# Gated delta-rule and pooling mixer block with convolutional GELU feed-forward layer

A Trainium2 kernel in Tile, and a series of changes to it. Each change is traced through the code, then its result is given.

The kernel runs one transformer block on 256 tokens: a mixer that joins a gated delta rule to windowed averages, an output projection, a gated feed-forward layer with a short convolution, and a last normalisation. All large weights are listed in `srcs`; `begin` loads each chunk on the sync queue and splits it into a rounded high part and a low remainder, and `weights()` hands the chunks out strictly in list order to its callers. Within the mixer, the closures in `later` are run at `c == 1` of the next `gemm_a`, the last one by the `while later` loop before `mix` closes, and the generator `gdn` advances by one yield per `side()` call until `drain()` finishes it. The pools `cpool`, `big` and `wpool` stay open throughout, whereas `mix` is closed before `ffn` is opened. Tile adds the semaphores that order the engines over each tile and frees a slot after its tile's last access.

## The inputs

The reference program's inputs, by name, type and shape:

~~~text
x: float32 [1, 256, 2048]
norm_mix_w: float32 [1, 2048]
w_in: float32 [1, 2048, 14368]
conv_qkv_w: float32 [1, 4, 6144]
a_log: float32 [1, 16]
dt_bias: float32 [1, 16]
gdn_norm_w: float32 [1, 128]
pool_w: float32 [1, 4, 512, 512]
pool_scale: float32 [1, 2048]
w_out: float32 [1, 2048, 2048]
norm_ffn_w: float32 [1, 2048]
w_up: float32 [1, 2048, 11264]
conv_ffn_w: float32 [1, 3, 5632]
conv_ffn_b: float32 [1, 5632]
w_down: float32 [1, 5632, 2048]
norm_final_w: float32 [2048]
~~~

## The kernel

This version passes the check below.

~~~python
from contextlib import ExitStack
import concourse.bass as bass
import concourse.tile as tile
from concourse import bass_utils, mybir
from concourse._compat import with_exitstack
F32 = mybir.dt.float32
F32R = mybir.dt.float32r
I32 = mybir.dt.int32
AF = mybir.ActivationFunctionType
ALU = mybir.AluOpType
P = 128
S = 256
D = 2048
NH = 16
KD = D // P
DFF = 5632
KF = DFF // P
EPS = 1e-6
WINDOWS = (2, 4, 8, 16)
PAD = 16
NB = 128 + PAD + 128
C_Q, C_K, C_V, C_Z = 0, 2048, 4096, 6144
C_B, C_P, C_GA, C_GB = 8192, 8224, 10272, 12320
B0 = 32
NR = P // B0
AHEAD = 2
WAIT = 5
@with_exitstack
def kernel_body(
    ctx: ExitStack,
    tc: tile.TileContext,
    x: bass.AP,
    norm_mix_w: bass.AP,
    w_in: bass.AP,
    conv_qkv_w: bass.AP,
    a_log: bass.AP,
    dt_bias: bass.AP,
    gdn_norm_w: bass.AP,
    pool_w: bass.AP,
    pool_scale: bass.AP,
    w_out: bass.AP,
    norm_ffn_w: bass.AP,
    w_up: bass.AP,
    conv_ffn_w: bass.AP,
    conv_ffn_b: bass.AP,
    w_down: bass.AP,
    norm_final_w: bass.AP,
    out: bass.AP,
):
    nc = tc.nc
    mm = nc.tensor.matmul
    cpool = ctx.enter_context(tc.tile_pool(name="cpool", bufs=1))
    big = ctx.enter_context(tc.tile_pool(name="big", bufs=1))
    wpool = ctx.enter_context(tc.tile_pool(name="wpool", bufs=3))
    dpool = ctx.enter_context(tc.tile_pool(name="dram", bufs=2, space=bass.MemoryType.DRAM))
    psm = ctx.enter_context(tc.tile_pool(name="psm", bufs=2, space=bass.MemoryType.PSUM))
    psg = ctx.enter_context(tc.tile_pool(name="psg", bufs=4, space=bass.MemoryType.PSUM))
    cnt = [0]
    def nm(s):
        cnt[0] += 1
        return f"{s}_{cnt[0]}"
    def pg(shape=(P, 512)):
        return psg.tile(list(shape), F32, tag="g", name=nm("psg"))
    def cols(w, base, nk):
        return [w[c * 256 : (c + 1) * 256, base : base + 512].rearrange("(k p) f -> p k f", p=P)
                for c in range(nk // 2)]
    srcs = []
    for g in range(4):
        for base in (C_K, C_Q, C_V, C_P, C_GB):
            srcs += cols(w_in[0], base + 512 * g, KD)
            if g == 0 and base == C_K:
                srcs += [w_in[0, c * 1024 : (c + 1) * 1024, C_B : C_B + P].rearrange("(k p) f -> p k f", p=P)
                         for c in range(2)]
        srcs += cols(pool_w[0, g], 0, 4)
        for base in (C_Z, C_GA):
            srcs += cols(w_in[0], base + 512 * g, KD)
    for c in range(4):
        srcs += cols(w_out[0], 512 * c, KD)
    for c in range(DFF // 512):
        srcs += cols(w_up[0], 512 * c, KD) + cols(w_up[0], DFF + 512 * c, KD)
    down = [cols(w_down[0], 512 * c, KF) for c in range(4)]
    srcs += [down[c][kp] for kp in range(KF // 2) for c in range(4)]
    made = []
    taken = [0]
    def weights():
        begin(taken[0] + AHEAD + 1)
        taken[0] += 1
        return made[taken[0] - 1]
    def begin(n):
        while len(made) < min(len(srcs), n):
            src = srcs[len(made)]
            shape = list(src.shape)
            raw = wpool.tile(shape, F32, tag="raw", name=nm("raw"), bufs=4)
            nc.sync.dma_start(raw, src)
            hi = wpool.tile(shape, F32R, tag="whi", name=nm("whi"))
            nc.scalar.copy(hi, raw)
            if shape[1] == 8:
                lo = None
                nc.vector.tensor_tensor(hi[:, :, 32:64], raw[:, :, 0:32], hi[:, :, 0:32].bitcast(F32),
                                        op=ALU.subtract)
            else:
                lo = wpool.tile(shape, F32R, tag="wlo", name=nm("wlo"))
                nc.vector.tensor_tensor(lo, raw, hi.bitcast(F32), op=ALU.subtract)
            made.append((hi, lo))
    side_work = [iter(())]
    def side():
        next(side_work[0], None)
    def drain():
        for _ in side_work[0]:
            pass
    def pm():
        return psm.tile([P, 2, 512], F32, tag="m", name=nm("psm"))
    later = []
    def gemm_a(lh, ll, nk):
        ps = pm()
        for c in range(nk // 2):
            if c == 1:
                while later:
                    later.pop(0)()
            hi, lo = weights()
            for kk in range(2):
                k = 2 * c + kk
                for t in range(2):
                    mm(ps[:, t, :], lh(k, t), hi[:, kk, :], start=(k == 0), stop=False)
                    mm(ps[:, t, :], ll(k, t), hi[:, kk, :], start=False, stop=False)
                    mm(ps[:, t, :], lh(k, t), lo[:, kk, :], start=False, stop=(k == nk - 1))
                side()
        return ps
    banks = [0]
    def gemm_b(rhl, nk):
        banks[0] ^= 1
        if banks[0]:
            pair = [pm(), pm()]
            ps = [pair[f // 2][:, f % 2].rearrange("p (a s) -> p a s", a=2) for f in range(4)]
        else:
            ps = [pg([P, 2, S]) for f in range(4)]
        for c in range(nk // 2):
            hi, lo = weights()
            for f in range(4):
                fs = slice(f * P, (f + 1) * P)
                for kk in range(2):
                    k = 2 * c + kk
                    mm(ps[f], hi[:, kk, fs], rhl(k), start=(k == 0), stop=False, skip_group_check=True)
                    mm(ps[f][:, 1, :], lo[:, kk, fs], rhl(k)[:, 0, :], start=False, stop=(k == nk - 1),
                       skip_group_check=True)
        return ps
    def merged(ps, dst):
        for f in range(4):
            low_half = fp.tile([P, S], F32, tag="lh", bufs=3, name=nm("lh"))
            nc.scalar.copy(low_half, ps[f][:, 1, :])
            nc.vector.tensor_tensor(dst[:, f, :], ps[f][:, 0, :], low_half, op=ALU.add)
        return dst
    def turned(src):
        out = []
        for f2 in range(2):
            pt = pg([P, 2, S])
            for ff in range(2):
                f = 2 * f2 + ff
                for t in range(2):
                    nc.tensor.transpose(pt[:, ff, t * P : (t + 1) * P], src[:, t, f * P : (f + 1) * P], ident)
            out.append(pt)
        return out
    ones = cpool.tile([P, P], F32, name="ones")
    nc.gpsimd.memset(ones, 1.0)
    ident = cpool.tile([P, P], F32, name="ident")
    nc.gpsimd.affine_select(ident, ones, pattern=[[-1, P]], compare_op=ALU.is_equal, fill=0.0, base=0,
                            channel_multiplier=1)
    epsx = cpool.tile([P, 2], F32, name="epsx")
    nc.gpsimd.memset(epsx, -0.5)
    def mtile(i, shape, dt, name):
        return big.tile(shape, dt, tag=f"m{i}", name=name)
    mix = tc.tile_pool(name="mix", bufs=1)
    mp = mix.__enter__()
    nmrows = mp.tile([KD, P], F32, tag="w1", name="nmrows")
    nc.scalar.dma_start(nmrows, norm_mix_w[0].rearrange("(r p) -> r p", p=P))
    x0 = []
    for c in range(4):
        xc = mtile(c, [P, 2, 512], F32, f"x0_{c}")
        nc.sync.dma_start(xc, x[0, :, c * 512 : (c + 1) * 512].rearrange("(t p) d -> p t d", p=P))
        x0.append(xc)
        begin(2 * c + 2)
    nmw = cpool.tile([P, KD], F32, name="nmw")
    pv = pg()
    nc.tensor.transpose(pv[:, :KD], nmrows, ident[:KD, :KD])
    nc.vector.tensor_copy(nmw, pv[:, :KD])
    xhl = big.tile([P, KD, 2, S], F32R, tag="xhl", name="xhl")
    xhi, xlo = xhl[:, :, 0, :], xhl[:, :, 1, :]
    for k2 in range(KD // 2):
        pt = pg([P, 2, S])
        for kk in range(2):
            k = 2 * k2 + kk
            for t in range(2):
                nc.tensor.transpose(pt[:, kk, t * P : (t + 1) * P], x0[k // 4][:, t, (k % 4) * P : (k % 4 + 1) * P],
                                    ident)
        for kk in range(2):
            k = 2 * k2 + kk
            nc.scalar.activation(xhi[:, k, :], pt[:, kk, :], AF.Copy, scale=nmw[:, k : k + 1])
            nc.vector.scalar_tensor_tensor(xlo[:, k, :], pt[:, kk, :], nmw[:, k : k + 1], xhi[:, k, :].bitcast(F32),
                                           op0=ALU.mult, op1=ALU.subtract)
    def xh(k, t):
        return xhi[:, k, t * P : (t + 1) * P]
    def xl(k, t):
        return xlo[:, k, t * P : (t + 1) * P]
    ps_k0 = gemm_a(xh, xl, KD)
    NV = 16 + KF
    V_FFN, V_CB = 0, 16
    vrows = mp.tile([NV, P], F32, tag="th", name="vrows")
    for off, n, src in ((V_FFN, 16, norm_ffn_w), (V_CB, KF, conv_ffn_b)):
        nc.scalar.dma_start(vrows[off : off + n, :], src[0].rearrange("(r p) -> r p", p=P))
    cqrows = mp.tile([96, 2, P], F32, tag="cy", bufs=2, name="cqrows")
    nc.scalar.dma_start(cqrows, conv_qkv_w.rearrange("o j (r p) -> (o j r) p", p=P)
                        .rearrange("(a q) p -> q a p", a=2))
    cfrows = mp.tile([66, 2, P], F32, tag="cy", bufs=2, name="cfrows")
    nc.scalar.dma_start(cfrows, conv_ffn_w.rearrange("o j (r p) -> (o j r) p", p=P)
                        .rearrange("(a q) p -> q a p", a=2))
    alb = cpool.tile([P, NH], F32, name="alb")
    nc.scalar.dma_start(alb, a_log[0].partition_broadcast(P))
    dtb = cpool.tile([P, NH], F32, name="dtb")
    nc.scalar.dma_start(dtb, dt_bias[0].partition_broadcast(P))
    vec = cpool.tile([P, NV], F32, name="vec")
    pv = pg()
    nc.tensor.transpose(pv[:, :NV], vrows, ident[:NV, :NV])
    nc.vector.tensor_copy(vec, pv[:, :NV])
    cqw = cpool.tile([P, 192], F32, name="cqw")
    pv = pg()
    for a in range(2):
        nc.tensor.transpose(pv[:, a * 96 : (a + 1) * 96], cqrows[:, a, :], ident[:96, :96])
    nc.vector.tensor_scalar(cqw, pv[:, :192], 0.5, None, op0=ALU.mult)
    cfw = cpool.tile([P, 132], F32, name="cfw")
    pv = pg()
    for a in range(2):
        nc.tensor.transpose(pv[:, a * 66 : (a + 1) * 66], cfrows[:, a, :], ident[:66, :66])
    nc.vector.tensor_copy(cfw, pv[:, :132])
    def scales(g):
        psb = mp.tile([P, 512], F32, tag="psb", name=nm("psb"))
        nc.scalar.dma_start(psb, pool_scale[0, 512 * g : 512 * g + 512].partition_broadcast(P))
        nc.gpsimd.tensor_scalar(psb, psb, 0.5, None, op0=ALU.mult)
        return psb
    gwb = mp.tile([P, P], F32, name="gwb")
    nc.scalar.dma_start(gwb, gdn_norm_w[0].partition_broadcast(P))
    def rstd_rows(ssq, dst):
        ms = cpool.tile([P, 2], F32, name=nm("ms"))
        nc.vector.tensor_scalar(ms, ssq, 1.0 / D, EPS, op0=ALU.mult, op1=ALU.add)
        rs = cpool.tile([P, 2], F32, name=nm("rs"))
        nc.gpsimd.tensor_tensor(rs, ms, epsx, op=ALU.pow)
        if dst is None:
            return rs
        pr = pg()
        for t in range(2):
            dg = cpool.tile([P, P], F32, tag="diag", bufs=2, name=nm("diag"))
            nc.vector.tensor_scalar(dg, ident, rs[:, t : t + 1], None, op0=ALU.mult)
            mm(pr[:, t * P : (t + 1) * P], ones, dg, start=True, stop=True)
        nc.vector.tensor_copy(dst, pr[:, :S])
        return rs
    ssq4 = cpool.tile([P, 2, 4], F32, tag="ssq4", name="ssq4a")
    for c in range(4):
        for t in range(2):
            junk = cpool.tile([P, 512], F32, tag="sqj", name=nm("junk"))
            nc.scalar.activation(junk, x0[c][:, t, :], AF.Square, accum_out=ssq4[:, t, c : c + 1])
    ssq = cpool.tile([P, 2], F32, name="ssq")
    nc.vector.tensor_reduce(ssq, ssq4, axis=mybir.AxisListType.X, op=ALU.add)
    rs1 = rstd_rows(ssq, None)
    rsh = cpool.tile([P, 2], F32, name="rsh")
    nc.vector.tensor_scalar(rsh, rs1, 0.5, None, op0=ALU.mult)
    rsq = cpool.tile([P, 2], F32, name="rsq")
    nc.vector.tensor_scalar(rsq, rs1, 0.25, None, op0=ALU.mult)
    tri = mp.tile([P, P], F32, name="tri")
    nc.gpsimd.affine_select(tri, ones, pattern=[[1, P]], compare_op=ALU.is_ge, fill=0.0, base=0,
                            channel_multiplier=-1)
    low = mp.tile([P, P], F32, name="low")
    nc.gpsimd.affine_select(low, ones, pattern=[[-1, P]], compare_op=ALU.is_gt, fill=0.0, base=0,
                            channel_multiplier=1)
    onesr = mp.tile([P, P], F32R, name="onesr")
    nc.vector.tensor_copy(onesr, ones)
    lowr = mp.tile([P, P], F32R, name="lowr")
    nc.vector.tensor_copy(lowr, low)
    def same_block(b, name, tag):
        e = mp.tile([P, P // b, b], F32, tag=tag, name=name)
        o3 = ones.rearrange("p (n b) -> p n b", b=b)
        nc.gpsimd.affine_select(e, o3, pattern=[[-b, P // b], [0, b]], compare_op=ALU.is_ge, fill=0.0,
                                base=0, channel_multiplier=1)
        nc.gpsimd.affine_select(e, e, pattern=[[b, P // b], [0, b]], compare_op=ALU.is_ge, fill=0.0,
                                base=b - 1, channel_multiplier=-1)
        return e
    eb = same_block(B0, "eb", "eb")
    idb = mp.tile([P, 8, B0], F32, name="idb")
    for cq in range(4):
        pr = slice(32 * cq, 32 * cq + 32)
        nc.gpsimd.affine_select(idb[pr], ones[pr, 0:1].unsqueeze(2).to_broadcast([32, 8, B0]),
                                pattern=[[-1, 8], [1, B0]], compare_op=ALU.is_equal, fill=0.0, base=-8 * cq,
                                channel_multiplier=0)
    tio = mp.tile([P, PAD], F32, name="tio")
    nc.gpsimd.iota(tio, pattern=[[1, PAD]], base=1, channel_multiplier=0, allow_small_or_imprecise_dtypes=True)
    icnt = mp.tile([P, 4, PAD], F32, name="icnt")
    for g, w in enumerate(WINDOWS):
        nc.vector.tensor_scalar(icnt[:, g, :], tio, float(w), None, op0=ALU.min)
    nc.vector.reciprocal(icnt, icnt)
    id2 = mp.tile([64, 32], F32, name="id2")
    nc.vector.tensor_tensor(id2, ident[:64, 0:32], ident[:64, 32:64], op=ALU.add)
    pba = pg([P, 2, S])
    for c in range(2):
        hi, lo = weights()
        for kk in range(8):
            k = 8 * c + kk
            mm(pba, hi[:, kk, :], xhl[:, k], start=(k == 0), stop=(k == KD - 1))
    bat = mp.tile([64, 2, S], F32, tag="u", name="bat")
    nc.vector.tensor_copy(bat, pba[:64])
    pbt = pg([P, 2, 32])
    for t in range(2):
        for a in range(2):
            mm(pbt[:, t, :], bat[:, a, t * P : (t + 1) * P], id2, start=(a == 0), stop=(a == 1))
    bas = mp.tile([P, 2, 32], F32, name="bas")
    for t in range(2):
        nc.vector.tensor_scalar(bas[:, t, :], pbt[:, t, :], rs1[:, t : t + 1], None, op0=ALU.mult)
    beta = mp.tile([P, 2, NH], F32, name="beta")
    nc.scalar.activation(beta, bas[:, :, 0:NH], AF.Tanh, scale=0.5)
    nc.vector.tensor_scalar(beta, beta, 0.5, 0.5, op0=ALU.mult, op1=ALU.add)
    av = mp.tile([P, 2, NH], F32, name="av")
    nc.vector.tensor_tensor(av, bas[:, :, NH : 2 * NH], dtb.unsqueeze(1).to_broadcast([P, 2, NH]), op=ALU.add)
    na = mp.tile([P, 2, NH], F32, name="na")
    nc.vector.tensor_scalar(na, av, -1.0, None, op0=ALU.mult)
    nc.vector.tensor_tensor(na, na, av, op=ALU.min)
    uu = mp.tile([P, 2, NH], F32, name="uu")
    nc.scalar.activation(uu, na, AF.Exp)
    s1 = mp.tile([P, 2, NH], F32, name="s1")
    nc.vector.tensor_scalar(s1, uu, 2.0, None, op0=ALU.add)
    nc.vector.reciprocal(s1, s1)
    nc.vector.tensor_tensor(s1, s1, uu, op=ALU.mult)
    s2 = mp.tile([P, 2, NH], F32, name="s2")
    nc.vector.tensor_tensor(s2, s1, s1, op=ALU.mult)
    lp = mp.tile([P, 2, NH], F32, name="lp")
    nc.vector.tensor_scalar(lp, s2, 2.0 / 19.0, 2.0 / 17.0, op0=ALU.mult, op1=ALU.add)
    for n in (15, 13, 11, 9, 7, 5, 3, 1):
        nc.vector.tensor_tensor(lp, lp, s2, op=ALU.mult)
        nc.vector.tensor_scalar(lp, lp, 2.0 / n, None, op0=ALU.add)
    nc.vector.tensor_tensor(lp, lp, s1, op=ALU.mult)
    nc.vector.tensor_scalar(av, av, 0.0, None, op0=ALU.max)
    nc.vector.tensor_tensor(lp, lp, av, op=ALU.add)
    ea = mp.tile([P, NH], F32, name="ea")
    nc.scalar.activation(ea, alb, AF.Exp)
    nc.vector.tensor_scalar(ea, ea, -1.0, None, op0=ALU.mult)
    glog = mp.tile([P, 2, NH], F32, name="glog")
    nc.vector.tensor_tensor(glog, lp, ea.unsqueeze(1).to_broadcast([P, 2, NH]), op=ALU.mult)
    ghi = mp.tile([P, 2, NH], F32R, name="ghi")
    nc.vector.tensor_copy(ghi, glog)
    glo = mp.tile([P, 2, NH], F32, name="glo")
    nc.vector.tensor_tensor(glo, glog, ghi.bitcast(F32), op=ALU.subtract)
    psd = pg([P, NH])
    mm(psd, low, glog[:, 0, :], start=True, stop=True)
    tail = mp.tile([P, NH], F32, name="tail")
    nc.vector.tensor_copy(tail, psd)
    bands = mp.tile([P, 4, NB], F32, name="bands")
    for g, win in enumerate(WINDOWS):
        bd = bands[:, g, :]
        nc.gpsimd.memset(bd, 1.0 / win)
        nc.vector.tensor_copy(bd[:, 0:PAD], icnt[:, g, :])
        for cs in (slice(0, P + PAD), slice(P + PAD, NB)):
            b = bd[:, cs]
            n = cs.stop - cs.start
            nc.gpsimd.affine_select(b, b, pattern=[[1, n]], compare_op=ALU.is_ge, fill=0.0, base=0,
                                    channel_multiplier=-1)
            nc.gpsimd.affine_select(b, b, pattern=[[-1, n]], compare_op=ALU.is_ge, fill=0.0, base=win - 1,
                                    channel_multiplier=1)
            nc.vector.tensor_tensor(b[:, 0:P], b[:, 0:P], ident, op=ALU.subtract)
    half = mp.tile([P, 2, 1], F32, name="half")
    nc.gpsimd.memset(half, 0.5)
    mhi = []
    mlo = []
    SH = 3
    vrow = dpool.tile([4, SH + S, 512], F32, tag="vrow", bufs=1, name="vrow")
    zr = mp.tile([P, 2, 512], F32, tag="mv", name="zr")
    nc.vector.memset(zr[:SH, 0, :], 0.0)
    for g in range(4):
        nc.scalar.dma_start(vrow[g, 0:SH, :], zr[:SH, 0, :])
    def evict(ps, by=None):
        by = rs1 if by is None else by
        e = mp.tile([P, 2, 512], F32, tag="ev", bufs=1, name=nm("ev"))
        for t in range(2):
            nc.scalar.activation(e[:, t, :], ps[:, t, :], AF.Copy, scale=by[:, t : t + 1])
        return e
    def v_taps(g):
        taps = []
        for n, tag in enumerate(("sz", "yb")):
            tp = mp.tile([P, 2, 512], F32, tag=tag, name=nm("taps"))
            for i in range(2):
                nc.sync.dma_start(tp[:, i, :], conv_qkv_w[0, 2 * n + i, C_V + 512 * g : C_V + 512 * g + 512]
                                  .partition_broadcast(P))
                taps.append(tp[:, i, :].unsqueeze(1).to_broadcast([P, 2, 512]))
        taps_of[g] = taps
    taps_of = {}
    moved_of = {}
    def v_moved(e, g, vt):
        nc.vector.tensor_tensor(vt, e, taps_of[g][3], op=ALU.mult)
        moved_of[g] = []
        for j in (1, 2, 3):
            m = mp.tile([P, 2, 512], F32, name=nm("mv"), **(dict(tag="cy", bufs=2) if j < 3 else dict(tag="mv")))
            nc.sync.dma_start(m, vrow[g, SH - j : SH - j + S, :].rearrange("(t p) d -> p t d", p=P))
            moved_of[g].append(m)
    def v_conv(g, vt):
        vt = vt.rearrange("p t h d -> p t (h d)")
        for j, m in zip((2, 1, 0), moved_of[g]):
            nc.vector.tensor_tensor(m, m, taps_of[g][j], op=ALU.mult)
            nc.vector.tensor_tensor(vt, vt, m, op=ALU.add)
            yield
        th = mp.tile([P, 2, 512], F32, tag="th", name=nm("th"))
        nc.scalar.activation(th, vt, AF.Tanh)
        yield
        nc.vector.scalar_tensor_tensor(vt, th, 1.0, vt, op0=ALU.add, op1=ALU.mult)
        yield
    def conv_silu(e, kind, g, dst):
        pts = turned(e)
        y = mp.tile([P, 4, S], F32, tag="cy", bufs=2, name=nm("cy"))
        for f in range(4):
            r = kind * 16 + 4 * g + f
            gs = pts[f // 2][:, f % 2, :]
            def w(j):
                return cqw[:, j * 48 + r : j * 48 + r + 1]
            nc.scalar.activation(y[:, f, :], gs, AF.Copy, scale=w(3))
            for j in (2, 1, 0):
                s = 3 - j
                nc.vector.scalar_tensor_tensor(y[:, f, s:], gs[:, : S - s], w(j), y[:, f, s:],
                                               op0=ALU.mult, op1=ALU.add)
        th = mp.tile([P, 4, S], F32, tag="th", name=nm("th"))
        nc.scalar.activation(th, y, AF.Tanh)
        nc.vector.scalar_tensor_tensor(dst, th, 1.0, y, op0=ALU.add, op1=ALU.mult)
    def gdn(g, kq, vt, conv, res):
        ga0 = mp.tile([P, 4, 512], F32, tag="ga0", name=nm("ga0"))
        ga1 = mp.tile([P, 4, 256], F32, tag="ga1", name=nm("ga1"))
        ssk = mp.tile([P, 2, 4], F32, tag="ssk", name=nm("ssk"))
        nk = mp.tile([P, 2, 4], F32, tag="nk", name=nm("nk"))
        sj = mp.tile([P, 2, 4], F32, tag="sj", name=nm("sj"))
        dec0 = mp.tile([P, 4, S], F32, tag="dec0", name=nm("dec0"))
        dec1 = mp.tile([P, 4, P], F32, tag="dec1", name=nm("dec1"))
        for hp in range(2):
            h0 = 2 * hp
            rx = []
            for part, gp in (("h", ghi.bitcast(F32)), ("l", glo)):
                r0 = mp.tile([P, 2, P], F32R, tag="r0" + part, name=nm("r0"))
                r1 = mp.tile([P, 2, P], F32R, tag="r1" + part, name=nm("r1"))
                for i in range(2):
                    hh = 4 * g + h0 + i
                    nc.vector.tensor_scalar(r0[:, i], tri, gp[:, 0, hh : hh + 1], None, op0=ALU.mult)
                    nc.vector.tensor_scalar(r1[:, i], tri, gp[:, 1, hh : hh + 1], None, op0=ALU.mult)
                rx.append((r0, r1))
            yield
            pd0 = pg([P, 2, P])
            pdx = pg([P, 2, P])
            pd1 = pg([P, 2, P])
            for n, (r0, r1) in enumerate(rx):
                mm(pd0, lowr, r0, start=(n == 0), stop=(n == 1))
                mm(pd1, lowr, r1, start=(n == 0), stop=(n == 1))
            for n, (r0, r1) in enumerate(rx):
                mm(pdx, onesr, r1, start=(n == 0), stop=(n == 1))
            nc.scalar.activation(dec0[:, h0 : h0 + 2, 0:P], pd0, AF.Exp)
            nc.scalar.activation(dec1[:, h0 : h0 + 2, :], pd1, AF.Exp)
            for i in range(2):
                hh = 4 * g + h0 + i
                nc.scalar.activation(dec0[:, h0 + i, P:S], pdx[:, i, :], AF.Exp, bias=tail[:, hh : hh + 1])
            for d in (dec0[:, h0 : h0 + 2, 0:P], dec1[:, h0 : h0 + 2, :]):
                nc.gpsimd.affine_select(d, d, pattern=[[0, 2], [1, P]], compare_op=ALU.is_ge, fill=0.0, base=0,
                                        channel_multiplier=-1)
            yield
        for hp in range(2):
            h0 = 2 * hp
            hs = slice(h0, h0 + 2)
            grams = []
            for h in (h0, h0 + 1):
                pg0 = pg()
                mm(pg0, kq[:, h, 0, 0:P], kq[:, h, :, :], start=True, stop=True)
                pg1 = pg([P, 2, P])
                mm(pg1, kq[:, h, 0, P:S], kq[:, h, :, P:S], start=True, stop=True)
                jk = mp.tile([P, P], F32, tag="jk", name=nm("jk"))
                for t, src in ((0, pg0[:, 0:P]), (1, pg1[:, 0, :])):
                    nc.vector.tensor_tensor_reduce(jk, src, ident, scale=1.0, scalar=0.0, op0=ALU.mult,
                                                   op1=ALU.add, accum_out=ssk[:, t, h : h + 1])
                grams.append((pg0, pg1))
                yield
            nc.vector.tensor_scalar(ssk[:, :, hs], ssk[:, :, hs], EPS, None, op0=ALU.add)
            nc.gpsimd.tensor_tensor(nk[:, :, hs], ssk[:, :, hs], half.to_broadcast([P, 2, 2]), op=ALU.pow)
            nc.vector.reciprocal(sj[:, :, hs], ssk[:, :, hs])
            nc.vector.tensor_tensor(sj[:, :, hs], sj[:, :, hs], beta[:, :, 4 * g + h0 : 4 * g + h0 + 2], op=ALU.mult)
            for h in (h0, h0 + 1):
                pg0, pg1 = grams[h - h0]
                nc.vector.scalar_tensor_tensor(ga0[:, h, :].rearrange("p (a s) -> p a s", a=2),
                                               pg0.rearrange("p (a s) -> p a s", a=2), sj[:, 0, h : h + 1],
                                               dec0[:, h, :].unsqueeze(1).to_broadcast([P, 2, S]),
                                               op0=ALU.mult, op1=ALU.mult)
                nc.vector.scalar_tensor_tensor(ga1[:, h, :].rearrange("p (a s) -> p a s", a=2),
                                               pg1, sj[:, 1, h : h + 1],
                                               dec1[:, h, :].unsqueeze(1).to_broadcast([P, 2, P]),
                                               op0=ALU.mult, op1=ALU.mult)
                yield
        def lt(h, t):
            return ga0[:, h, 0:P] if t == 0 else ga1[:, h, 0:P]
        cd = mp.tile([P, 2, 2, 2, B0], F32, tag="cd", name=nm("cd"))
        for r in range(NR):
            rs = slice(B0 * r, B0 * (r + 1))
            for t, gt in ((0, ga0), (1, ga1)):
                nc.gpsimd.tensor_copy(cd[rs, :, t], gt[rs, :, rs].rearrange("p (a i) c -> p a i c", a=2))
        cdd = dpool.tile([8, P, B0], F32, tag="cdd", name=nm("cdd"))
        nc.sync.dma_start(cdd.rearrange("q p i -> p q i"), cd.rearrange("p a t i c -> p (a t i) c"))
        lb = mp.tile([P, B0, B0], F32, tag="T", name=nm("lb"))
        for cq in range(4):
            nc.sync.dma_start(lb[32 * cq : 32 * cq + 32], cdd.rearrange("q (r j) i -> (q r) j i", j=B0))
        yield
        for _ in range(WAIT):
            yield
        tb = mp.tile([P, 8, B0], F32, tag="tb", name=nm("tb"))
        tmp = mp.tile([P, 8, B0], F32, tag="tmp", name=nm("tmp"))
        nc.vector.tensor_copy(tb, idb)
        for j in range(B0 - 1):
            tv = tmp[:, :, j + 1 :]
            nc.vector.tensor_tensor(tv, lb[:, j, j + 1 :].unsqueeze(1).to_broadcast([P, 8, B0 - 1 - j]),
                                    tb[:, :, j : j + 1].to_broadcast([P, 8, B0 - 1 - j]), op=ALU.mult)
            nc.vector.tensor_tensor(tb[:, :, j + 1 :], tb[:, :, j + 1 :], tv, op=ALU.subtract)
            if j % 3 == 2:
                yield
        tbd = dpool.tile([32, 4, 8 * B0], F32, tag="tbd", name=nm("tbd"))
        for cq in range(4):
            nc.sync.dma_start(tbd[:, cq], tb[32 * cq : 32 * cq + 32].rearrange("p c i -> p (c i)"))
        tct = mp.tile([P, 8, B0], F32, tag="r1l", name=nm("tct"))
        nc.sync.dma_start(tct, tbd.rearrange("(q r) a (c i) -> q (r a c) i", q=8, i=B0).rearrange("q p i -> p q i"))
        for _ in conv:
            yield
        for h in range(4):
            for t in range(2):
                nc.scalar.activation(vt[:, t, h, :], vt[:, t, h, :], AF.Copy, scale=nk[:, t, h : h + 1])
        for _ in range(WAIT - 3):
            yield
        tcm = mp.tile([P, 8, B0], F32, tag="r1h", name=nm("tcm"))
        nc.vector.transpose(tcm.rearrange("p q c -> p (q c)"), tct.rearrange("p q c -> p (q c)"))
        Ta = mp.tile([P, 8, P], F32, tag="T", name=nm("T"))
        TTa = mp.tile([P, 8, P], F32, tag="TT", name=nm("TT"))
        for hf in range(2):
            for tc_, dst in ((tcm, Ta), (tct, TTa)):
                qs = slice(4 * hf, 4 * hf + 4)
                nc.gpsimd.tensor_tensor(dst[:, qs].rearrange("p q (r c) -> p q r c", c=B0),
                                        tc_[:, qs].unsqueeze(2).to_broadcast([P, 4, NR, B0]),
                                        eb.unsqueeze(1).to_broadcast([P, 4, NR, B0]), op=ALU.mult)
            yield
        probs = [(t, i) for t in range(2) for i in range(2)]
        T = [Ta[:, 4 * hp : 4 * hp + 4].rearrange("p (t i) c -> p t i c", t=2) for hp in range(2)]
        TT = [TTa[:, 4 * hp : 4 * hp + 4].rearrange("p (t i) c -> p t i c", t=2) for hp in range(2)]
        pairs = [(slice(o, o + 32), slice(o + 32, o + 64)) for o in (0, 64)]
        U = []
        for hp in range(2):
            pu = pg([P, 2, 2, 32])
            for t, i in probs:
                for lo, up in pairs:
                    mm(pu[up, t, i, :], lt(2 * hp + i, t)[lo, up], T[hp][lo, t, i, lo], start=True, stop=True)
            u = mp.tile([P, 2, 2, 32], F32, tag="U", bufs=2, name=nm("U"))
            for lo, up in pairs:
                nc.scalar.copy(u[up], pu[up])
            U.append(u)
        yield
        for hp in range(2):
            px = pg([P, 2, 2, 32])
            for t, i in probs:
                for lo, up in pairs:
                    mm(px[up, t, i, :], TT[hp][up, t, i, up], U[hp][up, t, i, :], start=True, stop=True)
            for lo, up in pairs:
                nc.vector.tensor_scalar(T[hp][up, :, :, lo], px[up], -1.0, None, op0=ALU.mult)
                nc.vector.transpose(TT[hp][lo, :, :, up], T[hp][up, :, :, lo])
        yield
        lo, up = slice(0, 64), slice(64, 128)
        U = []
        for hp in range(2):
            pu = pg([P, 2, 2, 64])
            for t, i in probs:
                mm(pu[up, t, i, :], lt(2 * hp + i, t)[lo, up], T[hp][lo, t, i, lo], start=True, stop=True)
            u = mp.tile([P, 2, 2, 64], F32, tag="U", bufs=2, name=nm("U"))
            nc.scalar.copy(u[up], pu[up])
            U.append(u)
        yield
        for hp in range(2):
            px = pg([P, 2, 2, 64])
            for t, i in probs:
                mm(px[lo, t, i, :], U[hp][up, t, i, :], TT[hp][up, t, i, up], start=True, stop=True)
            nc.vector.tensor_scalar(TT[hp][lo, :, :, up], px[lo], -1.0, None, op0=ALU.mult)
        yield
        w1 = mp.tile([P, 4, P], F32, tag="w1", name=nm("w1"))
        w2 = mp.tile([P, 4, P], F32, tag="w2", name=nm("w2"))
        pw = pg([P, 4, P])
        for h in range(4):
            mm(pw[:, h, :], TT[h // 2][:, 0, h % 2, :], vt[:, 0, h, :], start=True, stop=True)
        nc.scalar.copy(w1, pw)
        yield
        pr = pg([P, 4, P])
        for h in range(4):
            mm(pr[:, h, :], ga0[:, h, P : 2 * P], w1[:, h, :], start=True, stop=True)
        nc.vector.tensor_tensor(vt[:, 1], vt[:, 1], pr, op=ALU.subtract)
        yield
        pw = pg([P, 4, P])
        for h in range(4):
            mm(pw[:, h, :], TT[h // 2][:, 1, h % 2, :], vt[:, 1, h, :], start=True, stop=True)
        nc.scalar.copy(w2, pw)
        yield
        q2 = kq[:, :, 1, :]
        nc.scalar.activation(q2, q2, AF.Square)
        po = [pg([P, 4, P]) for t in range(2)]
        for h in range(4):
            mm(po[0][:, h, :], ga0[:, h, 256:384], w1[:, h, :], start=True, stop=True)
        for h in range(4):
            mm(po[1][:, h, :], ga0[:, h, 384:512], w1[:, h, :], start=True, stop=False)
            mm(po[1][:, h, :], ga1[:, h, P : 2 * P], w2[:, h, :], start=False, stop=True)
        yield
        pn = pg([P, 2, 4])
        for t in range(2):
            for h in range(4):
                mm(pn[:, t, h : h + 1], q2[:, h, t * P : (t + 1) * P], ones[:, 0:1], start=True, stop=True)
        ro = mp.tile([P, 2, 4], F32, tag="ro", name=nm("ro"))
        so = mp.tile([P, 2, 4], F32, tag="so", name=nm("so"))
        for t in range(2):
            o2 = mp.tile([P, 4, P], F32, tag="dec1", name=nm("o2"))
            nc.scalar.activation(o2, po[t], AF.Square, scale=float(P) ** -0.5)
            nc.vector.tensor_reduce(so[:, t, :], o2, axis=mybir.AxisListType.X, op=ALU.add)
        yield
        nc.vector.tensor_scalar(ro, pn, EPS * P, EPS * EPS * P, op0=ALU.mult, op1=ALU.add)
        nc.vector.tensor_tensor(ro, ro, so, op=ALU.add)
        nc.gpsimd.tensor_tensor(ro, ro, epsx[:, 0:1].unsqueeze(2).to_broadcast([P, 2, 4]), op=ALU.pow)
        for t in range(2):
            nc.vector.tensor_scalar(ro[:, t, :], ro[:, t, :], rsq[:, t : t + 1], None, op0=ALU.mult)
        on = mp.tile([P, 2, 4, P], F32, tag="dec0", name=nm("on"))
        for t in range(2):
            nc.vector.tensor_tensor(on[:, t], po[t], ro[:, t, :].unsqueeze(2).to_broadcast([P, 4, P]), op=ALU.mult)
        yield
        res.append(on)
    for g in range(4):
        kq = mp.tile([P, 4, 2, S], F32, tag="kq", bufs=1, name=nm("kq"))
        for kind, dst in ((1, kq[:, :, 0, :]), (0, kq[:, :, 1, :])):
            ps = ps_k0 if kind == 1 and g == 0 else gemm_a(xh, xl, KD)
            e = evict(ps)
            later.append(lambda e=e, kind=kind, g=g, dst=dst: conv_silu(e, kind, g, dst))
        vt = mp.tile([P, 2, 4, P], F32, tag="vt", name=nm("vt"))
        vt2 = vt.rearrange("p t h d -> p t (h d)")
        res = []
        later.append(lambda g=g, kq=kq, vt=vt, res=res: side_work.__setitem__(0, gdn(g, kq, vt, v_conv(g, vt), res)))
        v_taps(g)
        e = evict(gemm_a(xh, xl, KD), rsh)
        nc.sync.dma_start(vrow[g, SH : SH + S, :].rearrange("(t p) d -> p t d", p=P), e)
        later.append(lambda e=e, g=g, vt2=vt2: v_moved(e, g, vt2))
        win = WINDOWS[g]
        psb = scales(g)
        ps = gemm_a(xh, xl, KD)
        e = evict(ps)
        phi = mtile(g, [P, 4, S], F32R, nm("phi"))
        plo = mtile(4 + g, [P, 4, S], F32R, nm("plo"))
        def pooled(e=e, g=g, phi=phi, plo=plo):
            for f2 in range(2):
                pt = pg([P, 2, S])
                for ff in range(2):
                    fs = slice((2 * f2 + ff) * P, (2 * f2 + ff + 1) * P)
                    mm(pt[:, ff, P:S], e[:, 1, fs], bands[:, g, P + PAD : NB], start=True, stop=False,
                       skip_group_check=True)
                    mm(pt[:, ff, 0 : P + PAD], e[:, 0, fs], bands[:, g, 0 : P + PAD], start=False, stop=True,
                       skip_group_check=True)
                fs = slice(2 * f2, 2 * f2 + 2)
                nc.scalar.copy(phi[:, fs, :], pt)
                nc.vector.tensor_tensor(plo[:, fs, :], pt, phi[:, fs, :].bitcast(F32), op=ALU.subtract)
        later.append(pooled)
        def gate(ps, tag):
            th = mp.tile([P, 2, 512], F32, tag=tag, name=nm("gate"))
            for t in range(2):
                nc.scalar.activation(th[:, t, :], ps[:, t, :], AF.Tanh, scale=rsh[:, t : t + 1])
            return th
        tb = gate(gemm_a(xh, xl, KD), "th")
        ps = gemm_a(lambda k, t: phi[:, k, t * P : (t + 1) * P], lambda k, t: plo[:, k, t * P : (t + 1) * P], 4)
        yb = mp.tile([P, 2, 512], F32, tag="yb", name=nm("yb"))
        nc.vector.tensor_tensor(yb, ps, psb.unsqueeze(1).to_broadcast([P, 2, 512]), op=ALU.mult)
        nc.vector.scalar_tensor_tensor(yb, tb, 1.0, yb, op0=ALU.add, op1=ALU.mult)
        ps = gemm_a(xh, xl, KD)
        sz = mp.tile([P, 2, 512], F32, tag="sz", name=nm("sz"))
        nc.vector.scalar_tensor_tensor(sz, gate(ps, "th"), 1.0, ps, op0=ALU.add, op1=ALU.mult)
        ta = gate(gemm_a(xh, xl, KD), "th")
        nc.vector.scalar_tensor_tensor(sz, ta, 1.0, sz, op0=ALU.add, op1=ALU.mult)
        sz4 = sz.rearrange("p t (h d) -> p (t h) d", h=4)
        nc.vector.tensor_tensor(sz4, sz4, gwb.unsqueeze(1).to_broadcast([P, 8, P]), op=ALU.mult)
        drain()
        nc.vector.tensor_tensor(sz, res[0].rearrange("p t h d -> p t (h d)"), sz, op=ALU.mult)
        nc.vector.tensor_tensor(sz, sz, yb, op=ALU.add)
        mh = mtile(g, [P, 4, S], F32R, f"mhi{g}")
        ml = mtile(4 + g, [P, 4, S], F32R, f"mlo{g}")
        mhi.append(mh)
        mlo.append(ml)
        def mixed(sz=sz, mh=mh, ml=ml):
            for f2, pt in enumerate(turned(sz)):
                fs = slice(2 * f2, 2 * f2 + 2)
                nc.scalar.copy(mh[:, fs, :], pt)
                nc.vector.tensor_tensor(ml[:, fs, :], pt, mh[:, fs, :].bitcast(F32), op=ALU.subtract)
        later.append(mixed)
    while later:
        later.pop(0)()
    mix.__exit__(None, None, None)
    def at(tiles):
        return lambda k, t: tiles[k // 4][:, k % 4, t * P : (t + 1) * P]
    fp = ctx.enter_context(tc.tile_pool(name="ffn", bufs=1))
    xt = fp.tile([P, 2, D], F32, name="xt")
    nc.scalar.dma_start(xt, x[0].rearrange("(t p) d -> p t d", p=P))
    fhl = big.tile([P, KD, 2, S], F32R, tag="xhl", name="fhl")
    fhi, flo = fhl[:, :, 0, :], fhl[:, :, 1, :]
    ssq4 = cpool.tile([P, 2, 4], F32, tag="ssq4", name="ssq4b")
    for c in range(4):
        ps = gemm_a(at(mhi), at(mlo), KD)
        xs = xt[:, :, c * 512 : (c + 1) * 512]
        nc.vector.tensor_tensor(xs, xs, ps, op=ALU.add)
        for t in range(2):
            jk = cpool.tile([P, 512], F32, tag="sqj", name=nm("sqj"))
            nc.scalar.activation(jk, xs[:, t, :], AF.Square, accum_out=ssq4[:, t, c : c + 1])
        for k2 in range(2):
            pt = pg([P, 2, S])
            for kk in range(2):
                k = 4 * c + 2 * k2 + kk
                for t in range(2):
                    nc.tensor.transpose(pt[:, kk, t * P : (t + 1) * P], xt[:, t, k * P : (k + 1) * P], ident)
            for kk in range(2):
                k = 4 * c + 2 * k2 + kk
                nw = vec[:, V_FFN + k : V_FFN + k + 1]
                nc.scalar.activation(fhi[:, k, :], pt[:, kk, :], AF.Copy, scale=nw)
                nc.vector.scalar_tensor_tensor(flo[:, k, :], pt[:, kk, :], nw, fhi[:, k, :].bitcast(F32),
                                               op0=ALU.mult, op1=ALU.subtract)
    ssq2 = cpool.tile([P, 2], F32, name="ssq2")
    nc.vector.tensor_reduce(ssq2, ssq4, axis=mybir.AxisListType.X, op=ALU.add)
    rb2 = cpool.tile([P, S], F32, tag="rb", name="rb2")
    rstd_rows(ssq2, rb2)
    hhi = []
    hlo = []
    rb2b = rb2.unsqueeze(1).to_broadcast([P, 4, S])
    for c in range(DFF // 512):
        ps = gemm_b(lambda k: fhl[:, k], KD)
        gs = fp.tile([P, 4, S], F32, tag="gs", bufs=2, name=nm("gs"))
        nc.vector.tensor_tensor(gs, merged(ps, gs), rb2b, op=ALU.mult)
        y = fp.tile([P, 4, S], F32, tag="y", name=nm("y"))
        for f in range(4):
            r = 4 * c + f
            nc.vector.tensor_scalar(y[:, f, :], gs[:, f, :], cfw[:, 2 * KF + r : 2 * KF + r + 1],
                                    vec[:, V_CB + r : V_CB + r + 1], op0=ALU.mult, op1=ALU.add)
            for j in (1, 0):
                s = 2 - j
                nc.vector.scalar_tensor_tensor(y[:, f, s:], gs[:, f, : S - s], cfw[:, j * KF + r : j * KF + r + 1],
                                               y[:, f, s:], op0=ALU.mult, op1=ALU.add)
        nc.scalar.activation(y, y, AF.Gelu)
        nc.gpsimd.tensor_tensor(y, y, rb2b, op=ALU.mult)
        ps = gemm_b(lambda k: fhl[:, k], KD)
        nc.vector.tensor_tensor(gs, merged(ps, gs), y, op=ALU.mult)
        if c < 4:
            hh = mtile(c, [P, 4, S], F32R, f"hhi{c}")
            hl = mtile(4 + c, [P, 4, S], F32R, f"hlo{c}")
        else:
            hh = fp.tile([P, 4, S], F32R, name=f"hhi{c}")
            hl = fp.tile([P, 4, S], F32R, name=f"hlo{c}")
        nc.scalar.copy(hh, gs)
        nc.vector.tensor_tensor(hl, gs, hh.bitcast(F32), op=ALU.subtract)
        hhi.append(hh)
        hlo.append(hl)
    nfin = big.tile([P, D], F32, tag="xhl", name="nfin")
    nc.scalar.dma_start(nfin, norm_final_w.partition_broadcast(P))
    acc = [[pg() for t in range(2)] for c in range(2)]
    for c in range(2):
        ps = pm()
        acc.append([ps[:, t, :] for t in range(2)])
    lh, ll = at(hhi), at(hlo)
    def down_part(kp, c, t, hi, lo):
        for kk in range(2):
            k = 2 * kp + kk
            mm(acc[c][t], lh(k, t), hi[:, kk, :], start=(k == 0), stop=False)
            mm(acc[c][t], ll(k, t), hi[:, kk, :], start=False, stop=False)
            mm(acc[c][t], lh(k, t), lo[:, kk, :], start=False, stop=(k == KF - 1))
    LAST = KF // 2 - 1
    for kp in range(LAST + 1):
        for c in range(4 if kp < LAST else 1):
            w = weights()
            for t in range(2):
                down_part(kp, c, t, *w)
    ws = [weights() for c in range(3)]
    ssq5 = cpool.tile([P, 2, 4], F32, name="ssq5")
    for t in range(2):
        for c in range(1, 4):
            down_part(LAST, c, t, *ws[c - 1])
        for c in range(4):
            xs = xt[:, t, c * 512 : (c + 1) * 512]
            nc.vector.tensor_tensor(xs, xs, acc[c][t], op=ALU.add)
            jk = cpool.tile([P, 512], F32, tag="sqj", name=nm("sqj"))
            nc.scalar.activation(jk, xs, AF.Square, accum_out=ssq5[:, t, c : c + 1])
        rs = cpool.tile([P, 1], F32, name=nm("rs"))
        nc.vector.tensor_reduce(rs, ssq5[:, t, :], axis=mybir.AxisListType.X, op=ALU.add)
        nc.vector.tensor_scalar(rs, rs, 1.0 / D, EPS, op0=ALU.mult, op1=ALU.add)
        nc.gpsimd.tensor_tensor(rs, rs, epsx[:, 0:1], op=ALU.pow)
        for c in (2, 3):
            xs = xt[:, t, c * 512 : (c + 1) * 512]
            nc.vector.tensor_tensor(xs, xs, nfin[:, c * 512 : (c + 1) * 512], op=ALU.mult)
        for c in (0, 2, 1, 3):
            xs = xt[:, t, c * 512 : (c + 1) * 512]
            if c < 2:
                nc.vector.scalar_tensor_tensor(xs, xs, rs, nfin[:, c * 512 : (c + 1) * 512],
                                               op0=ALU.mult, op1=ALU.mult)
            else:
                nc.scalar.activation(xs, xs, AF.Copy, scale=rs)
            nc.sync.dma_start(out[0, t * P : (t + 1) * P, c * 512 : (c + 1) * 512], xs)
_INS = ["x", "norm_mix_w", "w_in", "conv_qkv_w", "a_log", "dt_bias", "gdn_norm_w", "pool_w", "pool_scale",
        "w_out", "norm_ffn_w", "w_up", "conv_ffn_w", "conv_ffn_b", "w_down", "norm_final_w"]
_OUTS = [((1, 256, 2048), "float32")]
def kernel(**inputs):
    import numpy as _np
    import concourse.bacc as _bacc
    import concourse.tile as _tile
    from concourse import mybir as _mybir
    from concourse.bass_utils import run_bass_kernel_spmd as _run
    nc = _bacc.Bacc("TRN2", target_bir_lowering=False, num_devices=1)
    arrays, args = {}, []
    for name in _INS:
        a = _np.ascontiguousarray(inputs[name])
        if a.dtype.kind in "iu":
            a = a.astype(_np.int64)
        arrays[f"in_{name}_dram"] = a
        args.append(nc.dram_tensor(f"in_{name}_dram", a.shape, _mybir.dt.from_np(a.dtype), kind="ExternalInput").ap())
    for i, (shape, dtype) in enumerate(_OUTS):
        dt = _mybir.dt.from_np(_np.dtype(dtype))
        args.append(nc.dram_tensor(f"out_{i}_dram", shape, dt, kind="ExternalOutput").ap())
    with _tile.TileContext(nc, schedule_with_timeline_sim=True) as tc:
        kernel_body(tc, *args)
    r = _run(nc, [arrays], core_ids=[0])
    got = tuple(r.results[0][f"out_{i}_dram"] for i in range(len(_OUTS)))
    return got[0]
~~~

## The check

Each version is built for the chip and then run in the instruction-level simulator with its race detector on. The run must end, and the outputs must be finite and agree with the reference within bounds. A version can fail by a data race (a PSUM bank conflict among them), a semaphore race, a deadlock, NaN or inf, wrong values, a read of memory that it has not written, or a refusal by the build. The simulator fills memory that was never written with NaN and refuses most reads of bytes that still belong to an earlier tile. Tile gives a tile its slot at its first write; tiles of one tag take their slots in the order in which the code first writes them, while other ready work may be reordered; a deadlock over slots is found when the kernel is built.

## Change 1, to the kernel above

~~~diff
--- before.py
+++ after.py
@@ -366,47 +366,11 @@
     nc.gpsimd.memset(half, 0.5)
     mhi = []
     mlo = []
-    SH = 3
-    vrow = dpool.tile([4, SH + S, 512], F32, tag="vrow", bufs=1, name="vrow")
-    zr = mp.tile([P, 2, 512], F32, tag="mv", name="zr")
-    nc.vector.memset(zr[:SH, 0, :], 0.0)
-    for g in range(4):
-        nc.scalar.dma_start(vrow[g, 0:SH, :], zr[:SH, 0, :])
-    def evict(ps, by=None):
-        by = rs1 if by is None else by
+    def evict(ps):
         e = mp.tile([P, 2, 512], F32, tag="ev", bufs=1, name=nm("ev"))
         for t in range(2):
-            nc.scalar.activation(e[:, t, :], ps[:, t, :], AF.Copy, scale=by[:, t : t + 1])
+            nc.scalar.activation(e[:, t, :], ps[:, t, :], AF.Copy, scale=rs1[:, t : t + 1])
         return e
-    def v_taps(g):
-        taps = []
-        for n, tag in enumerate(("sz", "yb")):
-            tp = mp.tile([P, 2, 512], F32, tag=tag, name=nm("taps"))
-            for i in range(2):
-                nc.sync.dma_start(tp[:, i, :], conv_qkv_w[0, 2 * n + i, C_V + 512 * g : C_V + 512 * g + 512]
-                                  .partition_broadcast(P))
-                taps.append(tp[:, i, :].unsqueeze(1).to_broadcast([P, 2, 512]))
-        taps_of[g] = taps
-    taps_of = {}
-    moved_of = {}
-    def v_moved(e, g, vt):
-        nc.vector.tensor_tensor(vt, e, taps_of[g][3], op=ALU.mult)
-        moved_of[g] = []
-        for j in (1, 2, 3):
-            m = mp.tile([P, 2, 512], F32, name=nm("mv"), **(dict(tag="cy", bufs=2) if j < 3 else dict(tag="mv")))
-            nc.sync.dma_start(m, vrow[g, SH - j : SH - j + S, :].rearrange("(t p) d -> p t d", p=P))
-            moved_of[g].append(m)
-    def v_conv(g, vt):
-        vt = vt.rearrange("p t h d -> p t (h d)")
-        for j, m in zip((2, 1, 0), moved_of[g]):
-            nc.vector.tensor_tensor(m, m, taps_of[g][j], op=ALU.mult)
-            nc.vector.tensor_tensor(vt, vt, m, op=ALU.add)
-            yield
-        th = mp.tile([P, 2, 512], F32, tag="th", name=nm("th"))
-        nc.scalar.activation(th, vt, AF.Tanh)
-        yield
-        nc.vector.scalar_tensor_tensor(vt, th, 1.0, vt, op0=ALU.add, op1=ALU.mult)
-        yield
     def conv_silu(e, kind, g, dst):
         pts = turned(e)
         y = mp.tile([P, 4, S], F32, tag="cy", bufs=2, name=nm("cy"))
@@ -423,9 +387,10 @@
         th = mp.tile([P, 4, S], F32, tag="th", name=nm("th"))
         nc.scalar.activation(th, y, AF.Tanh)
         nc.vector.scalar_tensor_tensor(dst, th, 1.0, y, op0=ALU.add, op1=ALU.mult)
-    def gdn(g, kq, vt, conv, res):
+    def gdn(g, kq, vT, res):
         ga0 = mp.tile([P, 4, 512], F32, tag="ga0", name=nm("ga0"))
         ga1 = mp.tile([P, 4, 256], F32, tag="ga1", name=nm("ga1"))
+        vt = mp.tile([P, 2, 4, P], F32, tag="vt", name=nm("vt"))
         ssk = mp.tile([P, 2, 4], F32, tag="ssk", name=nm("ssk"))
         nk = mp.tile([P, 2, 4], F32, tag="nk", name=nm("nk"))
         sj = mp.tile([P, 2, 4], F32, tag="sj", name=nm("sj"))
@@ -520,11 +485,13 @@
             nc.sync.dma_start(tbd[:, cq], tb[32 * cq : 32 * cq + 32].rearrange("p c i -> p (c i)"))
         tct = mp.tile([P, 8, B0], F32, tag="r1l", name=nm("tct"))
         nc.sync.dma_start(tct, tbd.rearrange("(q r) a (c i) -> q (r a c) i", q=8, i=B0).rearrange("q p i -> p q i"))
-        for _ in conv:
+        for h in range(4):
             yield
-        for h in range(4):
+            pvt = pg([P, 2, P])
             for t in range(2):
-                nc.scalar.activation(vt[:, t, h, :], vt[:, t, h, :], AF.Copy, scale=nk[:, t, h : h + 1])
+                nc.tensor.transpose(pvt[:, t, :], vT[:, h, t * P : (t + 1) * P], ident)
+            for t in range(2):
+                nc.scalar.activation(vt[:, t, h, :], pvt[:, t, :], AF.Copy, scale=nk[:, t, h : h + 1])
         for _ in range(WAIT - 3):
             yield
         tcm = mp.tile([P, 8, B0], F32, tag="r1h", name=nm("tcm"))
@@ -627,18 +594,14 @@
         res.append(on)
     for g in range(4):
         kq = mp.tile([P, 4, 2, S], F32, tag="kq", bufs=1, name=nm("kq"))
-        for kind, dst in ((1, kq[:, :, 0, :]), (0, kq[:, :, 1, :])):
+        vT = mp.tile([P, 4, S], F32, tag="vT", bufs=1, name=nm("vT"))
+        for kind, dst in ((1, kq[:, :, 0, :]), (0, kq[:, :, 1, :]), (2, vT)):
+            if kind == 2:
+                res = []
+                later.append(lambda g=g, kq=kq, vT=vT, res=res: side_work.__setitem__(0, gdn(g, kq, vT, res)))
             ps = ps_k0 if kind == 1 and g == 0 else gemm_a(xh, xl, KD)
             e = evict(ps)
             later.append(lambda e=e, kind=kind, g=g, dst=dst: conv_silu(e, kind, g, dst))
-        vt = mp.tile([P, 2, 4, P], F32, tag="vt", name=nm("vt"))
-        vt2 = vt.rearrange("p t h d -> p t (h d)")
-        res = []
-        later.append(lambda g=g, kq=kq, vt=vt, res=res: side_work.__setitem__(0, gdn(g, kq, vt, v_conv(g, vt), res)))
-        v_taps(g)
-        e = evict(gemm_a(xh, xl, KD), rsh)
-        nc.sync.dma_start(vrow[g, SH : SH + S, :].rearrange("(t p) d -> p t d", p=P), e)
-        later.append(lambda e=e, g=g, vt2=vt2: v_moved(e, g, vt2))
         win = WINDOWS[g]
         psb = scales(g)
         ps = gemm_a(xh, xl, KD)
~~~

The value projection's convolution moves from shifted `vrow` rows read back from DRAM to `conv_silu` on the transposed layout, and `gdn` turns the resulting `vT` back into `vt`. Two things are to be checked: whether `conv_silu` has written all of `vT` before `gdn`, queued ahead of it in `later`, transposes it, and whether the values reach the tanh with exactly one factor of 0.5.

The lambda that installs `gdn` only creates a generator; its body advances by one yield per `side()`. It is popped at `c == 1` of the value `gemm_a`, which then makes fourteen calls on it, two for each `c` from 1 to 7. The pooling `gemm_a` makes the fifteenth and sixteenth at `c == 0` and then pops `conv_silu` with `kind` 2. Before its first transpose of `vT`, `gdn` passes 4 + 8 + 1 + 5 + 10 yields and the one that opens the `h` loop, 29 in all, so that transpose is emitted in call 30. By then `nc.vector.scalar_tensor_tensor(dst, th, 1.0, y, op0=ALU.add, op1=ALU.mult)` has been emitted, before call 17, over all of `vT`. Tile orders that write before the read.

`evict` scales by `rs1`, with no half in it. `cqw` holds the taps times 0.5, and `r` = 32 + 4g + f picks the value channels. Hence `y` is c/2 for a convolution c, and (tanh(c/2) + 1)·c/2 equals c·sigmoid(c). The half enters once, and transposing by `ident` changes no value. In `mix`, the 4 KiB slot of `vT` replaces the dropped 4 KiB slot `mv`, so the pool does not grow.

Verdict: it passes the check.

Result: the version passed the check.

## Change 2, on top of change 1

~~~diff
--- before.py
+++ after.py
@@ -684,7 +684,7 @@
     ssq2 = cpool.tile([P, 2], F32, name="ssq2")
     nc.vector.tensor_reduce(ssq2, ssq4, axis=mybir.AxisListType.X, op=ALU.add)
     rb2 = cpool.tile([P, S], F32, tag="rb", name="rb2")
-    rstd_rows(ssq2, rb2)
+    rs2 = rstd_rows(ssq2, rb2)
     hhi = []
     hlo = []
     rb2b = rb2.unsqueeze(1).to_broadcast([P, 4, S])
@@ -702,7 +702,6 @@
                 nc.vector.scalar_tensor_tensor(y[:, f, s:], gs[:, f, : S - s], cfw[:, j * KF + r : j * KF + r + 1],
                                                y[:, f, s:], op0=ALU.mult, op1=ALU.add)
         nc.scalar.activation(y, y, AF.Gelu)
-        nc.gpsimd.tensor_tensor(y, y, rb2b, op=ALU.mult)
         ps = gemm_b(lambda k: fhl[:, k], KD)
         nc.vector.tensor_tensor(gs, merged(ps, gs), y, op=ALU.mult)
         if c < 4:
@@ -741,7 +740,7 @@
             down_part(LAST, c, t, *ws[c - 1])
         for c in range(4):
             xs = xt[:, t, c * 512 : (c + 1) * 512]
-            nc.vector.tensor_tensor(xs, xs, acc[c][t], op=ALU.add)
+            nc.vector.scalar_tensor_tensor(xs, acc[c][t], rs2[:, t : t + 1], xs, op0=ALU.mult, op1=ALU.add)
             jk = cpool.tile([P, 512], F32, tag="sqj", name=nm("sqj"))
             nc.scalar.activation(jk, xs, AF.Square, accum_out=ssq5[:, t, c : c + 1])
         rs = cpool.tile([P, 1], F32, name=nm("rs"))
~~~

The per-token factor `rb2b` is no longer multiplied into the gated `y`; instead the down projection's sums in `acc` are scaled by `rs2` as they are added to `xt`. Two things are to be checked: whether `rs2` keeps its slot and values until its last read, past the writes of the later `rs` tiles, and whether a per-token factor on the up half commutes with everything up to `acc`.

`rs` in `rstd_rows` is an untagged tile of `cpool` named by `nm("rs")`, whose counter never repeats. Untagged tiles with different names keep separate slots: `hh = fp.tile([P, 4, S], F32R, name=f"hhi{c}")` makes seven such tiles in a pool of `bufs=1`, and all seven stay live until `down_part` reads them. `rs2` therefore has its own slot, and the two `[P, 1]` tiles `rs` of the final loop have others. Nothing writes `rs2` after its `pow`, so its read at `t` = 1, `c` = 3 finds the same values.

The convolution along tokens acts on the gate half only, which still takes `rb2b` before it. From the product of `y` with the up half onward each step is elementwise within a token or, in `down_part`, a sum over the 5632 channels of one token, so a per-token factor can be taken out of that sum. `lh(k, t)` is the stationary operand, which puts token 128t + p on partition p of `acc[c][t]`, the token of `rs2[p, t]`. The new line forms `acc` times `rs2` plus `xs`, leaving the residual unscaled.

Verdict: it passes the check.

Result: the version passed the check.

## Change 3, on top of change 1

~~~diff
--- before.py
+++ after.py
@@ -295,6 +295,9 @@
     for g, w in enumerate(WINDOWS):
         nc.vector.tensor_scalar(icnt[:, g, :], tio, float(w), None, op0=ALU.min)
     nc.vector.reciprocal(icnt, icnt)
+    nc.vector.tensor_scalar(icnt, icnt, 0.5, None, op0=ALU.mult)
+    idh = mp.tile([P, P], F32, name="idh")
+    nc.vector.tensor_scalar(idh, ident, 0.5, None, op0=ALU.mult)
     id2 = mp.tile([64, 32], F32, name="id2")
     nc.vector.tensor_tensor(id2, ident[:64, 0:32], ident[:64, 32:64], op=ALU.add)
     pba = pg([P, 2, S])
@@ -352,7 +355,7 @@
     bands = mp.tile([P, 4, NB], F32, name="bands")
     for g, win in enumerate(WINDOWS):
         bd = bands[:, g, :]
-        nc.gpsimd.memset(bd, 1.0 / win)
+        nc.gpsimd.memset(bd, 0.5 / win)
         nc.vector.tensor_copy(bd[:, 0:PAD], icnt[:, g, :])
         for cs in (slice(0, P + PAD), slice(P + PAD, NB)):
             b = bd[:, cs]
~~~

The averaging weights in `icnt` and in the `memset` of `bands` are halved, and a halved identity, `idh`, is built. Two things are to be checked: whether the pooled branch carries its factor of 0.5 exactly once across `bands` and the `psb` made by `scales`, and whether the identity term subtracted in each `bd` has the same factor as the averages beside it.

`scales` multiplies `psb` by 0.5. `tb` is the tanh of half the gate, and `nc.vector.scalar_tensor_tensor(yb, tb, 1.0, yb, op0=ALU.add, op1=ALU.mult)` multiplies by tanh plus one, which is twice a sigmoid. The half in `psb` already cancels that two, and the product with `pool_w` between them is linear. The halved `icnt` and `memset` therefore bring a second 0.5 onto the averages.

The identity is subtracted by `nc.vector.tensor_tensor(b[:, 0:P], b[:, 0:P], ident, op=ALU.subtract)`, with weight 1; `idh` is written and never read. Column 0 of each `bd` keeps row 0 alone. Its average weight was 1/min(1, w) = 1, which gave 1 − 1 = 0 in the version it starts from; now it is 0.5 − 1 = −0.5. Token 0 thus sends −0.5 times `e` into all four pooled groups where zero belongs. Beyond the first 16 tokens, window 2 has weights 0.25 and −0.75 for 0.5 and −0.5. These sums pass through `yb` and `w_out`, so `out` is wrong, token 0 included.

Verdict: it gives wrong values.

Result: the version gave wrong values.

~~~text
output 0 (1, 256, 2048): relative error 2.779e-01 (under 2e-2 is asked for); farthest at (0, 0, 72): 15.899962425231934 for -6.274338722229004
~~~

## Change 4, on top of change 1

~~~diff
--- before.py
+++ after.py
@@ -74,8 +74,8 @@
         srcs += cols(pool_w[0, g], 0, 4)
         for base in (C_Z, C_GA):
             srcs += cols(w_in[0], base + 512 * g, KD)
-    for c in range(4):
-        srcs += cols(w_out[0], 512 * c, KD)
+    outw = [cols(w_out[0], 512 * c, KD) for c in range(4)]
+    srcs += outw[0][:6] + outw[1][:2] + outw[0][6:] + outw[1][2:] + outw[2] + outw[3]
     for c in range(DFF // 512):
         srcs += cols(w_up[0], 512 * c, KD) + cols(w_up[0], DFF + 512 * c, KD)
     down = [cols(w_down[0], 512 * c, KF) for c in range(4)]
@@ -111,9 +111,9 @@
     def pm():
         return psm.tile([P, 2, 512], F32, tag="m", name=nm("psm"))
     later = []
-    def gemm_a(lh, ll, nk):
-        ps = pm()
-        for c in range(nk // 2):
+    def gemm_a(lh, ll, nk, steps=None, ps=None):
+        ps = pm() if ps is None else ps
+        for c in range(nk // 2) if steps is None else steps:
             if c == 1:
                 while later:
                     later.pop(0)()
~~~

The `w_out` chunks enter `srcs` in an order that interleaves the first two column blocks, and `gemm_a` gains optional `steps` and `ps` arguments. Two things are to be checked: whether each `weights()` call in the output projection receives the chunk that its `c` and column block require, and whether calls that omit `steps` and `ps` still cover every chunk and empty `later` at `c == 1`.

`made` is filled in the order of `srcs`, and `weights()` returns `made[taken[0] - 1]`; the loop variable `c` selects no chunk. The output projection still calls `gemm_a(at(mhi), at(mlo), KD)` four times, with eight `weights()` calls each. The first call receives `outw[0]` chunks 0 to 5, then `outw[1]` chunks 0 and 1 at `c` = 6 and 7. There `k` is 12 to 15, so `mhi[3]` meets rows 0–511 of columns 512–1023, inside the sums for columns 0–511. The second call receives `outw[0]` chunks 6 and 7 at `c` = 0 and 1: `mhi[0]` meets rows 1536–2047 of columns 0–511, inside the sums for columns 512–1023.

With both arguments omitted, the loop runs over `range(nk // 2)`, `ps` comes from `pm()`, and `c == 1` empties `later`; that place holds. Every `w_out` chunk is `[P, 2, 512]`, so no shape objects, and all 32 of them are still consumed before `w_up`. A quarter of the contraction for columns 0–1023 nevertheless uses foreign weights, and `xt` carries the wrong sums into `out`.

Verdict: it gives wrong values.

Result: the version gave wrong values.

~~~text
output 0 (1, 256, 2048): relative error 6.361e-01 (under 2e-2 is asked for); farthest at (0, 118, 550): -20.545015335083008 for 3.1759846210479736
~~~

## Change 5, to the kernel above

~~~diff
--- before.py
+++ after.py
@@ -423,9 +423,10 @@
         th = mp.tile([P, 4, S], F32, tag="th", name=nm("th"))
         nc.scalar.activation(th, y, AF.Tanh)
         nc.vector.scalar_tensor_tensor(dst, th, 1.0, y, op0=ALU.add, op1=ALU.mult)
-    def gdn(g, kq, vt, conv, res):
+    def gdn(g, kq, vT, res):
         ga0 = mp.tile([P, 4, 512], F32, tag="ga0", name=nm("ga0"))
         ga1 = mp.tile([P, 4, 256], F32, tag="ga1", name=nm("ga1"))
+        vt = mp.tile([P, 2, 4, P], F32, tag="vt", name=nm("vt"))
         ssk = mp.tile([P, 2, 4], F32, tag="ssk", name=nm("ssk"))
         nk = mp.tile([P, 2, 4], F32, tag="nk", name=nm("nk"))
         sj = mp.tile([P, 2, 4], F32, tag="sj", name=nm("sj"))
@@ -520,11 +521,13 @@
             nc.sync.dma_start(tbd[:, cq], tb[32 * cq : 32 * cq + 32].rearrange("p c i -> p (c i)"))
         tct = mp.tile([P, 8, B0], F32, tag="r1l", name=nm("tct"))
         nc.sync.dma_start(tct, tbd.rearrange("(q r) a (c i) -> q (r a c) i", q=8, i=B0).rearrange("q p i -> p q i"))
-        for _ in conv:
+        for h in range(4):
             yield
-        for h in range(4):
+            pvt = pg([P, 2, P])
             for t in range(2):
-                nc.scalar.activation(vt[:, t, h, :], vt[:, t, h, :], AF.Copy, scale=nk[:, t, h : h + 1])
+                nc.tensor.transpose(pvt[:, t, :], vT[:, h, t * P : (t + 1) * P], ident)
+            for t in range(2):
+                nc.scalar.activation(vt[:, t, h, :], pvt[:, t, :], AF.Copy, scale=nk[:, t, h : h + 1])
         for _ in range(WAIT - 3):
             yield
         tcm = mp.tile([P, 8, B0], F32, tag="r1h", name=nm("tcm"))
@@ -627,18 +630,14 @@
         res.append(on)
     for g in range(4):
         kq = mp.tile([P, 4, 2, S], F32, tag="kq", bufs=1, name=nm("kq"))
-        for kind, dst in ((1, kq[:, :, 0, :]), (0, kq[:, :, 1, :])):
+        vT = mp.tile([P, 4, S], F32, tag="vT", bufs=1, name=nm("vT"))
+        for kind, dst in ((1, kq[:, :, 0, :]), (0, kq[:, :, 1, :]), (2, vT)):
+            if kind == 2:
+                res = []
+                later.append(lambda g=g, kq=kq, vT=vT, res=res: side_work.__setitem__(0, gdn(g, kq, vT, res)))
             ps = ps_k0 if kind == 1 and g == 0 else gemm_a(xh, xl, KD)
             e = evict(ps)
             later.append(lambda e=e, kind=kind, g=g, dst=dst: conv_silu(e, kind, g, dst))
-        vt = mp.tile([P, 2, 4, P], F32, tag="vt", name=nm("vt"))
-        vt2 = vt.rearrange("p t h d -> p t (h d)")
-        res = []
-        later.append(lambda g=g, kq=kq, vt=vt, res=res: side_work.__setitem__(0, gdn(g, kq, vt, v_conv(g, vt), res)))
-        v_taps(g)
-        e = evict(gemm_a(xh, xl, KD), rsh)
-        nc.sync.dma_start(vrow[g, SH : SH + S, :].rearrange("(t p) d -> p t d", p=P), e)
-        later.append(lambda e=e, g=g, vt2=vt2: v_moved(e, g, vt2))
         win = WINDOWS[g]
         psb = scales(g)
         ps = gemm_a(xh, xl, KD)
~~~

The value path now runs through `conv_silu` into a new tile `vT`, which `gdn` transposes into `vt`, while the definitions and setup of the `vrow` path, `zr` included, stay. Two things are to be checked: whether `vT` is completely written before `gdn` transposes it, and whether the `mix` pool, holding `vT` beside the `mv` slot of `zr`, fits in SBUF with the other open pools.

`conv_silu` with `kind` 2 is popped at `c == 1` of the pooling `gemm_a`, after sixteen `side()` calls on `gdn`. The first transpose of `vT` lies behind 29 yields, and one vector instruction over the full `[P, 4, S]` fills the tile, so the write precedes the read.

Per partition, `wpool` holds 4 + 3 + 3 slots of 4 KiB, 40 KiB. `big` holds `m0` to `m7` at 4 KiB and `xhl` at 32, making 64. `cpool` holds 7.125, each tile rounded up to 32 bytes. The Trainium skill's SBUF page gives about 208 KiB usable, which leaves 96.875 KiB or less.

In `mix`, `kq`, `ga0` and the two `cy` slots need 24 KiB. Eleven 4 KiB slots need 44: `th`, `mv`, `ev`, `vt`, `vT`, `ga1`, `dec0`, `T`, `TT`, `sz`, `yb`. `w1`, `w2`, `psb`, `u`, `dec1` and `U` need 12; `idb`, the four `r0`/`r1` slots, `cd`, `tb` and `tmp` 8; `bands` 4.25; seven 512-byte tiles 3.5; the small ones 2.25. The sum is 98 KiB. `zr` still claims `mv` beside the new `vT`, and the pool cannot be placed.

Verdict: the build refuses it.

Result: the version was refused by the build.

~~~text
ValueError: Not enough space for pool "mix" with 98 kb per partition, max_allocated=0 in MemoryType.SB. There was 96.71875 kb per partition left
  Pool allocated at kernel.py:173
  line 819, in kernel: kernel_body(tc, *args)
~~~
